# A change to a kernel

A Trainium2 kernel in raw Bass. Each change is traced through the code before it is run; then its result is given, and at the end why.

## The inputs

From the reference program:

~~~python
D_MODEL = 1024
BATCH = 1
SEQ = 256
DEPTH = 2
MEM_LEN = 256
CONV_CH = D_MODEL // 4
CONV_WIDTH = 31
CONV_PAD = (CONV_WIDTH - 1) // 2
DIFF_HEADS = 4
DIFF_W = D_MODEL // 2
DIFF_DV = DIFF_W // DIFF_HEADS
DIFF_DH = DIFF_DV // 2
DIFF_QK_W = DIFF_HEADS * 2 * DIFF_DH
MEM_HEADS = 4
MEM_W = D_MODEL // 4
MEM_DH = MEM_W // MEM_HEADS
MIX_W = CONV_CH + DIFF_W + MEM_W
IN_W = 2 * CONV_CH + 2 * DIFF_QK_W + DIFF_W + MEM_W
D_FF = 4 * D_MODEL
N_BUCKETS = 32
MAX_DISTANCE = 128
Q_BLOCK = 128
ALPHA = (2.0 * DEPTH) ** 0.25
BETA = (8.0 * DEPTH) ** -0.25
LN_EPS = 1e-5
DEPTH_2 = 1
CHUNK = 64
EPS = 1e-6
ATTN_HEADS = 16
HEAD_DIM = 64
Q_RANK = 256
KV_RANK = 128
IDX_HEADS = 16
IDX_DIM = 64
TOPK_MAX = 256
NUM_BUCKETS = 32
D_INNER = 2 * D_MODEL
SSD_HEADDIM = 64
SSD_HEADS = D_INNER // SSD_HEADDIM
SSD_GROUPS = 8
D_STATE = 128
CONV_W = 4
CONV_DIM = D_INNER + 2 * SSD_GROUPS * D_STATE
D_FF_2 = -(-8 * D_MODEL // (3 * 256)) * 256
IN_COLS = int(sum(IN_SIZES))
def setup_inputs(seed=0):
    out = dict(first_inputs(seed))
    for name, value in second_inputs(seed + 1).items():
        if name != "x":
            out[name + "_2"] = value
    return out
def setup_inputs(seed=0):
    import zlib
    import numpy as np
    out = dict(_drawn_inputs(seed))
    spreads = {}
    factors = {'conv_b': 7.12,
     'conv_ln_g': 8.0,
     'conv_ln_b': 8.0,
     'lambda_q1': 3.715,
     'lambda_k1': 3.048,
     'lambda_q2': 4.105,
     'lambda_k2': 4.213,
     'diff_norm_g': 8.0,
     'post_norm_mix_2': 3.797,
     'pre_norm_ffn_2': 2.833,
     'post_norm_ffn_2': 4.113,
     'q_norm_2': 5.859,
     'kv_norm_2': 8.0,
     'rel_bias_2': 4.253,
     'kidx_norm_2': 6.589,
     'conv_b_2': 8.0,
     'd_skip_2': 3.568,
     'ssd_norm_2': 4.002}
    for name, (base, spread) in spreads.items():
        noise = np.random.default_rng([zlib.crc32(name.encode()), seed]).standard_normal(out[name].shape)
        drawn = base * np.exp(spread * noise) if base else spread * noise
        out[name] = __import__('jax').numpy.asarray(drawn.astype(out[name].dtype))
    for name, factor in factors.items():
        out[name] = (out[name] * factor).astype(out[name].dtype)
    return out
~~~

## The kernel

This version passes the check below. Parts that the changes do not touch are left out, as marked.

~~~python
from contextlib import ExitStack
import numpy as np
import concourse.bass as bass
from concourse import mybir
ALU = mybir.AluOpType
ACT = mybir.ActivationFunctionType
F32 = mybir.dt.float32
I32 = mybir.dt.int32
X = mybir.AxisListType.X
P = 128
T = 256
TT = T // P
D = 1024
DC = D // P
DEPTH = 2
FF = 4 * D
FC = FF // P
# ... lines 18 to 22 left out
RING = 3
ACCS = 4
UCOLS = 512
UROWS = 8
LAYER_UNITS = 30
ADA_UP, ADA_DOWN = (1, 3, 5), (0, 2, 4)
LAYER_ACCS = 20
OUT_BANKS = (2, 3, 0, 1)
H, Q = T // 2, UCOLS // 2
UP_UNITS, DOWN_UNITS = FF // UCOLS, 2 * (FF // (UROWS * P))
FFN_UNITS = UP_UNITS + DOWN_UNITS
# ... lines 34 to 40 stand in the diff
SHARED_ROWS = {"emb_ln_g": (0, 8), "emb_ln_b": (8, 8), "ada_b_2": (16, 48), "pre_norm_mix_2": (64, 8),
               "post_norm_mix_2": (72, 8), "pre_norm_ffn_2": (80, 8), "post_norm_ffn_2": (88, 8),
               "q_norm_2": (96, 2), "kv_norm_2": (98, 1), "ssd_norm_2": (99, 16), "c_2": (115, 8)}
def layer_units():
    units = [("w_mem_kv", 0, 8, 0, 512)]
    units += [("w_in", 0, 8, c, min(UCOLS, 2304 - c)) for c in range(0, 2304, UCOLS)]
    units += [("w_out", 0, 8, c, UCOLS) for c in range(0, D, UCOLS)]
    ada = [("ada_w_2", 0, 8, j * UCOLS, UCOLS) for j in range(6)]
    for j in range(UP_UNITS):
        units += [("w_up", 0, 8, j * UCOLS, UCOLS)]
        if j in ADA_UP:
            units += [ada.pop(0)]
    for j in range(DOWN_UNITS):
        units += [("w_down", j // 2 * UROWS, 8, j % 2 * UCOLS, UCOLS)]
        if j in ADA_DOWN:
            units += [ada.pop(0)]
    assert len(units) == LAYER_UNITS
    return units
def ffn_positions():
    names = [u[0] for u in layer_units()]
    return ([n for n, name in enumerate(names) if name in ("w_up", "w_down")],
            [n for n, name in enumerate(names) if name == "ada_w_2"])
# ... lines 63 to 65 left out
HEADS2 = 16
# ... lines 67 to 77 left out
COL_Z, COL_XBC, COL_DT, COL_GA, COL_GB = 464, 2512, 6608, 6640, 7664
def block_units():
    def cols(name, first, n, kn=8):
        return [[(name, 0, kn, c, UCOLS, 0)] for c in range(first, first + n, UCOLS)]
    units = [[("w_in_2", 0, 8, 0, COL_Z, 0)], [("w_uq_2", 0, 2, 0, 2048, 0)], [("w_qidx_2", 0, 2, 0, 1024, 0)]]
# ... lines 83 to 91 left out
BLOCK_UNITS = block_units()
EARLY_BIAS = 3
BIAS_END = (2, 4, 6, 13, 15, 17, 19, 21)
def tail_units():
# ... lines 96 to 98 left out
    for n in range(first_z, len(BLOCK_UNITS)):
        name, k0, kn = BLOCK_UNITS[n][0][:3]
# ... lines 101 to 104 left out
TAIL = tail_units()
# ... lines 106 to 112 left out
    before = 16 * DEPTH * LAYER_UNITS // RING
# ... lines 114 to 125 left out
def build(nc, a, out, stop=None):
    with ExitStack() as ctx:
        def sb(name, shape, dt=F32):
            return ctx.enter_context(nc.sbuf_tensor(name, shape, dt))
        def sem(name):
            return ctx.enter_context(nc.semaphore(name))
        ring = sb("ring", [P, RING, UROWS, UCOLS])
        ident = sb("ident", [P, P])
        sumcol = sb("sumcol", [P, 1])
        ones = sb("ones", [P, 4, P])
        pcol = sb("pcol", [P, 5, P])
# ... lines 137 to 145 left out
        hid = sb("hid", [P, FC, T])
        big = sb("big", [P, 32, T])
        memT, bias1 = big[:, 0:8, :], big[:, 8:16, :]
# ... lines 149 to 151 left out
        small, kz = mid[:, 0:12, :], mid[:, 12:24, :].rearrange("p (j c) t -> p j c t", j=2)
        vm, qmT = small[:, 0:2, :], small[:, 2:4, :]
# ... lines 154 to 164 left out
        diff = sb("diff", [32, P])
        groups = sb("groups", [P, 4, HEADS2])
        tab2 = sb("tab2", [32, HEADS2])
        coef = sb("coef", [P, HEADS2])
# ... lines 169 to 200 left out
        bias2 = hid[:, :, :].rearrange("p (t h) s -> p t h s", t=TT)
        xtok2 = hid[:, 0:16, :].rearrange("p a b -> p (a b)").rearrange("p (t d) -> p t d", t=TT)
        ys = hid[:, 16:32, :]
# ... lines 204 to 210 left out
        otok = hid[:, 16:24, :].rearrange("p a b -> p (a b)").rearrange("p (t d) -> p t d", t=TT)
        mod = sb("mod", [P, DEPTH, 24])
        silc = sb("silc", [P, 2, DC])
# ... lines 214 to 220 stand in the diff
        oneh = hid[0:32, 28:30, :].rearrange("p a b -> p (a b)")
        tab1 = sb("tab1", [32, 4])
        bn = sb("bn", [P, TT, 2, 6])
        mv = sb("mv", [P, TT, 2])
# ... lines 225 to 231 stand in the diff
        ptb = ctx.enter_context(nc.psum_tensor("ptb", [P, 4, P], F32))
        pvw = ctx.enter_context(nc.psum_tensor("pvw", [P, 4, P], F32))
        pvb = pvw[:, 0:2, :]
# ... lines 235 to 237 left out
        def halves3(t, kn):
            return t.rearrange("p a b -> p (a b)")[:, 0:3 * kn * H].rearrange("p (i k t) -> p i k t", i=3, k=kn)
# ... lines 240 to 253 left out
        mix2 = hid[:, 0:8, :]
        smix = hid[:, 8:16, :].rearrange("p a b -> p (a b)").rearrange("p (i k t) -> p i k t", i=4, k=4)
        shid2 = [halves3(b, kn) for b, kn in ((hid[:, 0:6, :], 4), (hid[:, 6:12, :], 4), (hid[:, 24:29, :], 3))]
# ... lines 257 to 260 left out
        gain_diag = hid[:, 28:32, :].rearrange("p a (i n) -> p (a i) n", n=P)
        squared = ysq[:, 0, :]
        ssq, ssum, rdown = dtv[:, 0, 0:8].rearrange("p (t i) -> p t i", t=TT), dtv[:, 1, 0:TT], dtv[:, 1, TT:2 * TT]
        z4 = work[:, 0:8, :].rearrange("p (a b) t -> p a b t", a=2)
# ... lines 265 to 270 stand in the diff
        used = sem("used")
        filled = sem("filled")
        drained = sem("drained")
# ... lines 274 to 277 left out
        le_ready, zeroed = sem("le_ready"), sem("zeroed")
# ... lines 279 to 303 left out
        pos_in, consts2_in, adm_ready = sem("pos_in"), sem("consts2_in"), sem("adm_ready")
# ... lines 305 to 314 left out
        units = layer_units()
        block = ctx.enter_context(nc.Block())
        def rows_of(name, dram):
            return dram.rearrange("(r p) -> r p", p=P)
        SMALL_DMAS = len(LAYER_ROWS) + len(SHARED_ROWS) + 4
# ... lines 320 to 328 stand in the diff
            sp.dma_start(lam[:, :, 2:4], a["k_lam"]).then_inc(lam_in, 16)
            for i, name in enumerate(("lambda_q1", "lambda_k1", "lambda_q2", "lambda_k2")):
                sp.dma_start(lqk[:, i, :], a[name].rearrange("(o l) d -> o (l d)", o=1).broadcast_to([P, DEPTH * 64]))\
                    .then_inc(lam_in, 16)
            for name, (r, n) in SHARED_ROWS.items():
                src = a[name].rearrange("b (r p) -> (b r) p", p=P) if name == "c_2" else a[name].rearrange("(r p) -> r p", p=P)
                sp.dma_start(prow[r:r + n, 2, :], src).then_inc(small_in, 16)
            sp.dma_start(prow[:, 3, :], a["conv_w_2"].rearrange("t (c p) -> (t c) p", p=P)).then_inc(small_in, 16)
            sp.dma_start(prow[0:32, 4, :], a["conv_b_2"].rearrange("(c p) -> c p", p=P)).then_inc(small_in, 16)
            for j in range(2):
# ... lines 339 to 351 stand in the diff
                flat = ring[:, s].rearrange("p k n -> p (k n)")
                for name, k0, kn, c0, cn, at_col in parts:
                    if name == "w_uv_2":
                        sp.dma_start(flat[:, 0:1024].rearrange("p (h d) -> p h d", d=64),
                                     a[name].rearrange("h c d -> c h d")).then_inc(loaded[s], 16)
                        continue
                    src = a[name][k0 * P:(k0 + kn) * P, c0:c0 + cn].rearrange("(k p) n -> p k n", p=P)
                    dst = ring[:, s, 0:kn, at_col:at_col + cn] if cn <= UCOLS else flat[:, 0:kn * cn].rearrange("p (k n) -> p k n", n=cn)
                    sp.dma_start(dst, src).then_inc(loaded[s], 16)
            for n in range(2 * TT):
                h, t = n // 2, n % 2
                sp.wait_ge(out_ready, n + 1)
                sp.dma_start(out[0, t * P:(t + 1) * P, 512 * h:512 * h + 512], otok_h[:, t, h, :]).then_inc(stored, 16)
            sp.wait_ge(stored, 16 * 2 * TT)
        @block.gpsimd
        def _(pool):
            for dst, name in ((tri, "k_tri"), (lo, "k_lo"), (diff, "k_diff"), (tab2, "rel_bias_2")):
                pool.dma_start(dst[:, :], a[name]).then_inc(consts2_in, 16)
            pool.dma_start(groups[:, :, :], a["k_groups"]).then_inc(consts2_in, 16)
            for i, name in enumerate(("dt_bias_2", "a_log_2", "d_skip_2")):
                pool.dma_start(per_head[:, i, :], a[name].rearrange("(o h) -> o h", o=1).broadcast_to([P, SSD_HEADS]))\
                    .then_inc(consts2_in, 16)
            positions = a["positions_2"]
            for g in range(4):
                pool.dma_start(posk[32 * g:32 * g + 32, :], positions[:, 64 * g:64 * g + 64].broadcast_to([32, 64])).then_inc(pos_in, 16)
# ... lines 377 to 384 stand in the diff
                    first = h * P * 2 * T + T - 1 - t * P
                    src = strips[first:first + P * (2 * T - 1)].rearrange("(p j) -> p j", p=P)[:, 0:T]
                    pool.dma_start(bias1[:, h * TT + t, :], src).then_inc(bias_in, 16)
            for l in range(DEPTH):
# ... lines 389 to 391 left out
                for q in range(4):
                    a11, a12 = hid[:, 8 * q:8 * q + 4, 0:H], hid[:, 8 * q + 4:8 * q + 8, 0:H]
                    a21, a22 = hid[:, 8 * q:8 * q + 4, H:T], hid[:, 8 * q + 4:8 * q + 8, H:T]
# ... lines 395 to 419 left out
            for q, kn in enumerate((4, 4, 3)):
                c = 8 * q
                pool.wait_ge(hf_ready, min(4 * q + 4, FC2 // 2))
                token_sums2(44 + 4 * q, hid2[:, c:c + kn, 0:H], hid2[:, c + kn:c + 2 * kn, 0:H], hid2[:, c:c + kn, H:T],
                            hid2[:, c + kn:c + 2 * kn, H:T],
                            shid2[q][:, 0], shid2[q][:, 1], hid2[:, c:c + kn, H:T], shid2[q][:, 2])
        @block.scalar
        def _(act):
            steps = Steps(act, act_seq)
            act.sem_inc(drained, ACCS)
# ... lines 430 to 432 left out
            for name, (r, n) in LAYER_ROWS.items():
                if name == "conv_w":
                    src = a[name].rearrange("l t (c p) -> (t c) l p", p=P)
                else:
                    src = a[name].rearrange("l (r p) -> r l p", p=P)
                act.dma_start(prow[r:r + n, 0:DEPTH, :], src).then_inc(small_in, 16)
            bank = [0]
            def full():
                act.wait_ge(filled, bank[0] + 1)
                bank[0] += 1
                return acc[(bank[0] - 1) % ACCS]
            act.preload_act_table_set("natural_log_exp_and_others")
            for j in range(4):
                b = full()
                act.activation(memT[:, 2 * j:2 * j + 2, :], b[:, :, :], ACT.Copy).then_inc(drained, 1)
# ... lines 448 to 467 stand in the diff
                for i in range(2):
                    c = 2 * j + i
                    ins = act.activation(x[:, c, :], b[:, i, :], ACT.Identity, scale=pcol[:, 2, c:c + 1],
                                         bias=pcol[:, 2, 8 + c:9 + c])
                    ins.then_inc(drained if i else x_ready, 1)
# ... lines 473 to 478 left out
            def weights_back(i, n):
                act.wait_ge(t_full, l * STEPS + i + 1)
                act.activation(pt[:, i % 2, 0:n, :], ptb[:, 0:n, :], ACT.Copy).then_inc(pt_ready, 1)
            def output_back(i):
# ... lines 483 to 487 left out
                else:
                    ins = act.activation(dst, pvb[:, 0, :], ACT.Copy)
# ... lines 490 to 505 left out
            def statistics():
                for i in range(2):
                    act.activation(st[:, i, :], full()[:, 0, :], ACT.Copy).then_inc(drained, 1)
# ... lines 509 to 514 left out
            for l in range(DEPTH):
                bank[0] = 0
                def full():
                    act.wait_ge(filled, l * LAYER_ACCS + HEAD_ACCS + bank[0] + 1)
                    bank[0] += 1
# ... lines 520 to 531 stand in the diff
                    ins = biased(ca[:, i, :], b[:, i, :], i)
                ins.then_inc(drained, 1)
                b = full()
                for i in range(2):
                    ins = act.activation(ce[:, i, :], b[:, i, :], ACT.Exp, bias=lcol[:, i:i + 1], scale=-1.0)
                ins.then_inc(drained, 1)
                for j in range(2):
                    b = full()
                    for i in range(2):
                        ins = biased(qT[:, 2 * j + i, :], b[:, i, :], 4 + 2 * j + i)
                    ins.then_inc(drained, 1)
                for j in range(2):
                    b = full()
                    for i in range(2):
                        c = 2 * j + i
                        for m, half in enumerate((slice(0, 64), slice(64, 128))):
                            ins = act.activation(kz[half, m, c, :], b[half, i, :], ACT.Identity, bias=pc[half, 8 + c:9 + c])
                    ins.then_inc(drained, 1)
                for k in range(STEPS + 2):
                    slot(k)
                    if k < 2:
                        b = full()
                        act.activation(v[:, 2 * k:2 * k + 2, :], b[:, :, :], ACT.Copy).then_inc(drained, 1)
                    elif k < 4:
                        b = full()
                        biased(qmT[:, k - 2, :], b[:, 0, :], 14 + k).then_inc(drained, 1)
                    elif k in (4, 6, 8, 10):
                        h = (k - 4) // 2
                        b = full()
                        act.activation(rst[:, h % 2, :], b[:, 0, :], ACT.Ln, bias=LN_EPS).then_inc(drained, 1)
                        act.wait_ge(drained, l * LAYER_ACCS + HEAD_ACCS + ACCS + bank[0])
                        act.activation(rst[:, h % 2, :], rst[:, h % 2, :], ACT.Exp, scale=-0.5).then_inc(rms_ready, 1)
                    if k == 5:
                        b = full()
                        act.activation(cst[:, 0, :], b[:, 0, :], ACT.Copy).then_inc(drained, 1)
# ... lines 567 to 569 left out
                    if k == 7:
                        b = full()
                        act.activation(cst[:, 1, :], b[:, 0, :], ACT.Ln, bias=LN_EPS).then_inc(drained, 1)
                        act.wait_ge(drained, l * LAYER_ACCS + HEAD_ACCS + ACCS + bank[0])
# ... lines 574 to 593 left out
                def first_bank(g):
                    act.wait_ge(ma_full, GROUPS * l + g + 1)
                    act.wait_ge(mz_free, GROUPS * l + g + 1)
                    act.activation(m13, acc[2 * (1 - g % 2)][:, :, :], ACT.Copy).then_inc(ma_free, 1)
                def hidden(g):
# ... lines 599 to 603 left out
                    act.activation(hid[:, 4 * g:4 * g + 4, :], hid[:, 4 * g:4 * g + 4, :], ACT.Square).then_inc(h_ready, 1)
# ... lines 605 to 611 left out
                act.activation(mod[:, l:l + 1, :].rearrange("p o c -> p (o c)"),
                               ptb[:, 0, 0:24], ACT.Copy).then_inc(ada_back, 1)
# ... lines 614 to 622 left out
            def copied(dst, src, func=ACT.Copy, **more):
                act.activation(dst, src, func, **more).then_inc(drained, 1)
            def own_drain():
                act.wait_ge(drained, DONE + bank[0])
# ... lines 627 to 642 left out
            act.wait_ge(consts2_in, 16 * 8)
# ... lines 644 to 680 left out
            def output_back2(i):
                act.wait_ge(o_full, DEPTH * STEPS + i + 1)
                t, j = i // 8, i % 8
                act.activation(q2[:, 2 * j:2 * j + 2, t * P:(t + 1) * P], pvb[:, :, :], ACT.Copy).then_inc(o_drained, 1)
# ... lines 685 to 739 left out
            def first_bank2(k):
                act.wait_ge(ma_full, TAIL_G + k + 1)
                act.wait_ge(mz_free, TAIL_G + k + 1)
                act.activation(quads[:, 6:8, :], acc[2 * ((k + 1) % 2)][:, :, :], ACT.Copy).then_inc(ma_free, 1)
# ... lines 744 to 752 left out
            def square_z(k):
                act.wait_ge(zy_ready, k + 1)
                act.activation(hid[:, 4 * k:4 * k + 4, :], ys[:, 4 * k:4 * k + 4, :], ACT.Square).then_inc(zsq_ready, 1)
# ... lines 756 to 776 left out
            for j in range(4):
                act.wait_ge(xres_ready, 2 * j + 2)
                act.activation(hid[:, 8 + 2 * j:10 + 2 * j, :], x[:, 2 * j:2 * j + 2, :], ACT.Square).then_inc(xsq_ready, 1)
# ... lines 780 to 804 left out
        def _(dve):
            steps = Steps(dve, dve_seq)
            tt, ts, stt = dve.tensor_tensor, dve.tensor_scalar, dve.scalar_tensor_tensor
            dve.sem_inc(s_free, 2)
# ... lines 809 to 814 stand in the diff
            dve.memset(pre[:, :, :, :], 0.0)
            dve.wait_ge(x_in, 16)
            for t in range(TT):
# ... lines 818 to 820 left out
            for t in range(TT):
                ins = dve.bn_aggr(mv[:, t, :], bn[:, t, :, :].rearrange("p a b -> p (a b)"))
            ins.then_inc(xnorm, 1)
# ... lines 824 to 831 stand in the diff
            steps.sync()
            dve.tensor_reduce(le[:, 0, :, :], lpr[:, :, :].rearrange("p i (l d) -> p i l d", l=DEPTH), X, ALU.add)\
               .then_inc(le_ready, 1)
# ... lines 835 to 841 left out
            steps.link(tt(silc[:, 1, :], silc[:, 0, :], pcol[:, 2, 115:123], ALU.mult))
            def logits(i):
                dve.wait_ge(s_full, l * STEPS + i + 1)
                if i < DIFF_STEPS:
                    bias = bias1[:, i:i + 1, :].broadcast_to([P, 2, T])
# ... lines 847 to 852 left out
            def attention(i, diff=False):
# ... lines 854 to 865 left out
            def ada_sums(j):
                n = ADA_AT[j]
                dve.wait_ge(loaded[n % RING], 16 * (LAYER_UNITS // RING * l + n // RING + 1))
# ... lines 869 to 892 left out
            def normalise(drained_value):
                dve.wait_ge(drained, drained_value)
# ... lines 895 to 908 left out
            def weight_sums(u):
# ... lines 910 to 912 left out
                dve.wait_ge(loaded[n % RING], 16 * (LAYER_UNITS // RING * l + n // RING + 1))
# ... lines 914 to 931 left out
            def combine(g):
# ... lines 933 to 941 left out
                tt(pair01, m13[:, 0:1, :].broadcast_to([P, 2, T]), acc[2 * s + 1][:, :, :], ALU.add).then_inc(mb_free, 1)
                dve.wait_ge(mb_free, before + 3)
                dve.wait_ge(mc_full, before + 1)
                tt(pair23, pair01[:, 1:2, :].broadcast_to([P, 2, T]), scr[s][:, :, :], ALU.add).then_inc(c_step, 1)
# ... lines 946 to 951 left out
            dve.wait_ge(consts2_in, 16 * 8)
# ... lines 953 to 959 left out
            steps.link(dve.tensor_copy(postf[:, :], post[:, :]))
            for t in range(TT):
                steps.mark(ts(adm[:, t, :], posq, postf[:, t:t + 1], None, ALU.is_le))
# ... lines 963 to 976 stand in the diff
                dve.wait_ge(drained, done - 0)
                steps.mark(dve.tensor_copy(pc[:, 0:127], pcol[:, l:l + 1, 0:127].rearrange("p o c -> p (o c)")))
                steps.mark(dve.tensor_copy(lc[:, :], lam[:, l:l + 1, :].rearrange("p o c -> p (o c)")))
                steps.sync()
                steps.mark(ts(lcol[:, 0:2], pc[:, 2:4], -1.0, None, ALU.mult))
                steps.mark(ts(lcol[:, 2:6], pc[:, 12:16], lc[:, 1:2], None, ALU.mult))
                steps.sync()
                ts(lcol[:, 6:7], pc[:, 64:65], lc[:, 2:3], None, ALU.mult).then_inc(cur_ready, 1)
                dve.wait_ge(drained, done + 4)
# ... lines 986 to 990 left out
                for tap in range(1, TAPS):
                    for c in range(2):
                        steps.sync(1)
                        w = pc[:, 65 + 2 * tap + c:66 + 2 * tap + c]
                        ins = stt(cy[:, c, :], upad[:, c, tap:tap + T], w, cy[:, c, :], ALU.mult, ALU.add)
                        if tap == TAPS - 1 and c == 1:
# ... lines 997 to 1002 stand in the diff
                    if k >= 1:
                        attention(k - 1, k - 1 < DIFF_STEPS)
# ... lines 1005 to 1009 left out
                    if k == 5:
                        dve.wait_ge(drained, done + 14)
# ... lines 1012 to 1046 left out
            def bank_out(n):
                dve.wait_ge(drained, DONE + n)
            def times_rstd(dst, src, count):
                dve.wait_ge(rstd_ready, DEPTH + count)
                for j in range(4):
                    pair = slice(2 * j, 2 * j + 2)
                    tt(dst[:, pair, :], src[:, pair, :], over(stw[:, 1, :], 2), ALU.mult).then_inc(yn_ready, 1)
# ... lines 1054 to 1067 left out
            stt(kvn[:, :], kvki[:, 0, :], pcol[:, 2, 98:99], latr[0][:, 1, :], ALU.mult, ALU.mult).then_inc(lat_ready, 1)
            dve.wait_ge(lat_rstd, 2)
            for i in range(2):
                half = slice(64 * i, 64 * i + 64)
# ... lines 1072 to 1075 left out
            def conv2(b2, taps=range(TAPS2)):
                if taps[0] == 0:
                    bank_out(35 + b2)
                for tap in taps:
                    for i in range(2):
                        c = 2 * b2 + i
                        w = pcol[:, 3, 32 * tap + c:32 * tap + c + 1]
                        src = pre[:, b2 % 2, i, tap:tap + T]
# ... lines 1084 to 1108 left out
            def select(t):
# ... lines 1110 to 1112 left out
                src = isc
                for r in range(TOPK // 8):
# ... lines 1115 to 1117 left out
                    src = iwork
# ... lines 1119 to 1202 left out
            def unit_sums(m, t):
                n, k, kn, first, last = TAIL[m]
                w, base = ring[:, n % RING], TAIL_T + 4 * m
                b11, b12, b21, b22 = w[:, 0:kn, 0:Q], w[:, 0:kn, Q:], w[:, kn:2 * kn, 0:Q], w[:, kn:2 * kn, Q:]
                dve.wait_ge(loaded[n % RING], arrived(n))
                if m >= 2 and not TAIL[m - 2][4]:
                    dve.wait_ge(t_free, DEPTH * (DOWN_UNITS - 2) + long_units_before(m - 1))
                tt(t[:, 0, 0:kn], b12, b11, ALU.subtract).then_inc(t_ready, 1)
                tt(b12, b22, b12, ALU.subtract).then_inc(t_ready, 1)
                dve.wait_ge(t_ready, base + 1)
                tt(t[:, 1, 0:kn], b22, t[:, 0, 0:kn], ALU.subtract).then_inc(t_ready, 1)
                dve.wait_ge(t_ready, base + 3)
                tt(t[:, 2, 0:kn], b21, t[:, 1, 0:kn], ALU.subtract).then_inc(t_ready, 1)
            def combine2(k, c11, c12, c21, c22):
# ... lines 1217 to 1224 left out
                tt(flat[:, 2:4, :], flat[:, 1:2, :].broadcast_to([P, 2, T]), scr[s][:, :, :], ALU.add).then_inc(c_step, 1)
# ... lines 1226 to 1238 left out
            def combine2_tokens(k, h):
# ... lines 1240 to 1247 left out
                tt(flat[:, 2:4, :], flat[:, 1:2, :].broadcast_to([P, 2, T]), scr[s][:, :, :], ALU.add).then_inc(c_step, 1)
# ... lines 1249 to 1264 left out
            def gained(k):
                dve.wait_ge(zsq_ready, k + 1)
                for c in range(4 * k, 4 * k + 4):
                    ts(ys[:, c, :], ys[:, c, :], pcol[:, 2, 99 + c:100 + c], None, ALU.mult).then_inc(gy_ready, 1)
# ... lines 1269 to 1283 left out
            def mixed_half(h, i):
                c, half, v = 4 * h, slice(i * H, i * H + H), quads[:, 4 * i:4 * i + 2, :].rearrange("p s (a t) -> p (s a) t", t=H)
                n = 2 * h + i
                tt(v, v, sgb[:, c:c + 4, half], ALU.mult).then_inc(mix_step, 1)
                dve.wait_ge(mix_step, n + 1)
                tt(mix2[:, c:c + 4, half], v, ya[:, c:c + 4, half], ALU.add).then_inc(mix2_ready, 1)
# ... lines 1290 to 1333 left out
            for h in range(2):
                for t in range(TT):
                    dve.wait_ge(filled, HEAD_ACCS + DEPTH * LAYER_ACCS + 85 + 2 + 2 * h + t + 1)
                    dve.tensor_copy(otok_h[:, t, h, :], acc[(85 + 2 + 2 * h + t) % ACCS][:, :, :].rearrange("p a b -> p (a b)"))\
                       .then_inc(drained, 1)
# ... lines 1339 to 1370 left out
        def _(pe):
            bank = [0]
            units_done = [0]
            to_release = [0]
            def mm(dst, w, m, start, stop):
                ins = pe.matmul(dst, w, m, start=start, stop=stop, skip_group_check=True)
                if to_release[0] and not stop:
                    to_release[0] -= 1
                    ins.then_inc(used, 1)
                return ins
            def head_bank():
                b = acc[bank[0] % ACCS]
# ... lines 1383 to 1389 stand in the diff
                for i in range(2):
                    for t in range(TT):
# ... lines 1392 to 1413 stand in the diff
                for i in range(2):
                    for t in range(TT):
                        c = 2 * j + i
                        ins = pe.transpose(b[:, i, t * P:(t + 1) * P], xtok[:, t, c * P:(c + 1) * P], ident[:, :])
                ins.then_inc(filled, 1)
            def scores(i):
# ... lines 1420 to 1422 left out
                for j in range(2):
                    ins = pe.matmul(scr[i % 2][:, j, :], q[:, t * P:(t + 1) * P], kz[:, j, h, :], start=True, stop=True)
                ins.then_inc(s_full, 1)
            def transposes(i, pairs):
                pe.wait_ge(at_ready, l * STEPS + i + 1)
                pe.wait_ge(pt_ready, l * STEPS + i + 1)
                for j in range(pairs):
                    for kt in range(TT):
                        ins = pe.transpose(ptb[:, 2 * j + kt, :], at[:, i % 2, j, kt * P:(kt + 1) * P], ident[:, :])
# ... lines 1432 to 1457 left out
            def product(w, a, dst, first, last, written=None, tokens=False):
                kn = a.shape[1]
# ... lines 1460 to 1470 left out
            def seven(w, t, t_base, group, s, z, z_first, z_wait, a11, a12, a22, s_of, s_sem, s_base, order, first, last,
                      written=(None, None), a22_ready=None, tokens=False):
                kn = a11.shape[1]
                for m in order:
# ... lines 1475 to 1487 left out
                    elif m == "m6":
                        pe.wait_ge(t_ready, t_base + 3)
                        pe.wait_ge(s_sem, s_base + 3)
                        ins = product(t[:, 1, 0:kn], s_of[1], acc[2 * s + 1][:, 1, :], False, last, None, tokens)
                        if last:
                            ins.then_inc(mb_full, 1)
                    elif m == "m5":
# ... lines 1495 to 1498 left out
                        product(t[:, 0, 0:kn], s_of[0], scr[s][:, 1, :], first, last, None, tokens)
                    elif m == "m7":
                        pe.wait_ge(t_ready, t_base + 2)
                        pe.wait_ge(s_sem, s_base + 2)
                        ins = product(w[:, 0:kn, Q:], s_of[2], scr[s][:, 0, :], False, last, None, tokens)
                        if last:
                            ins.then_inc(mc_full, 1)
                    else:
# ... lines 1507 to 1509 left out
                        if z_wait:
                            pe.wait_ge(mz_free, group + 1)
# ... lines 1512 to 1518 stand in the diff
                done = l * LAYER_ACCS + HEAD_ACCS
                def free_bank():
                    pe.wait_ge(drained, done + bank[0] + 1)
                    bank[0] += 1
                    return acc[(bank[0] - 1) % ACCS]
                def ready(n):
                    pe.wait_ge(drained, done + ACCS + n)
                def next_unit():
                    n = units_done[0]
                    pe.wait_ge(loaded[n % RING], 16 * (LAYER_UNITS // RING * l + n // RING + 1))
                    units_done[0] += 1
                    return ring[:, n % RING]
                def features(w, tiles, moving, written=None):
                    for j in range(0, len(tiles), 2):
                        b = free_bank()
                        for i, c in enumerate(tiles[j:j + 2]):
                            for k in range(DC):
                                if written is not None and j == 0 and i == 0:
                                    pe.wait_ge(written[0], written[1] + k + 1)
                                ins = mm(b[:, i, :], w[:, k, c * P:(c + 1) * P], moving[:, k, :], k == 0, k == DC - 1)
                        ins.then_inc(filled, 1)
                def with_residual(t):
                    for c in range(DC):
                        mm(out_bank[t][c // 4][:, c % 4 * P:(c % 4 + 1) * P], y[:, c, t * P:(t + 1) * P], ident[:, :], c % 4 == 0, False)
                def token_tile(t, n, c):
# ... lines 1544 to 1546 left out
                    for i in range(2):
                        ins = mm(out_bank[t][i], mixed[:, c, t * P:(t + 1) * P], ws[i][:, c, :], False, c == 7)
                    if c == 7:
                        ins.then_inc(tok_full, 1)
                def features_back(t, i):
                    pe.wait_ge((ytok_low, ytok_high)[i], TT * l + t + 1)
                    if t:
                        pe.wait_ge((xlow_ready, xhigh_ready)[i], DC * l + 4)
# ... lines 1555 to 1568 stand in the diff
                    features(next_unit(), [0, 1, 2, 3], x)
                    to_release[0] += 1
                for k in range(STEPS + 2):
                    if k == 0:
                        ready(8)
                    if k == 2:
                        ready(10)
                    if k == DIFF_STEPS - 1:
                        ready(12)
                    slot(k)
                    if k < 2:
                        if k == 0:
                            w = next_unit()
                        b = free_bank()
                        for kk in range(DC):
                            ins = mm(b[:, :, :], x[:, kk, k * P:(k + 1) * P], w[:, kk, :], kk == 0, kk == DC - 1)
                        ins.then_inc(filled, 1)
                        if k == 1:
                            to_release[0] += 1
                    elif k < 4:
                        if k == 2:
                            w = next_unit()
                        features(w, [k - 2], x)
                        if k == 3:
                            to_release[0] += 1
                    elif k in (4, 6, 8, 10):
# ... lines 1595 to 1597 left out
                        pe.matmul(b[:, 0, :], ones[:, 2, :], osq, start=True, stop=True).then_inc(filled, 1)
                    if k == 5:
# ... lines 1600 to 1603 left out
                        ins.then_inc(filled, 1)
                    if k == 7:
# ... lines 1606 to 1609 left out
                        ins.then_inc(filled, 1)
# ... lines 1611 to 1635 left out
                def statistics():
# ... lines 1637 to 1641 left out
                    last.then_inc(filled, 1)
                    ins.then_inc(filled, 1)
# ... lines 1644 to 1683 left out
            done = DEPTH * LAYER_ACCS + HEAD_ACCS
            def next_unit():
                n = units_done[0]
                pe.wait_ge(loaded[n % RING], arrived(n))
                units_done[0] += 1
                return ring[:, n % RING]
            def mean_squares(semaphore, first, per, src, chunks, which=0, col=0, b=None, last=True):
# ... lines 1691 to 1696 left out
                if last:
                    ins.then_inc(filled, 1)
                return b
            def mean_squares2(semaphore, first, per, src, chunks, which=0):
# ... lines 1701 to 1704 left out
            def bias_products(ci):
                pe.wait_ge(step_ready, ci + 1)
                for t in range(TT):
# ... lines 1708 to 1712 left out
                    ins.then_inc(filled, 1)
# ... lines 1714 to 1726 left out
            ins.then_inc(filled, 1)
# ... lines 1728 to 1731 left out
            ins.then_inc(filled, 1)
# ... lines 1733 to 1744 left out
            ins.then_inc(filled, 1)
            for n in (16, 8):
                w = next_unit().rearrange("p k n -> p (k n)")
                for j in range(0, n, 2):
# ... lines 1749 to 1753 left out
                    ins.then_inc(filled, 1)
# ... lines 1755 to 1780 left out
            for b2 in range(16):
# ... lines 1782 to 1798 left out
                ins.then_inc(filled, 1)
# ... lines 1800 to 1809 left out
            ins.then_inc(filled, 1)
# ... lines 1811 to 1813 left out
            for j in range(4):
                b = free_bank()
                for h in range(4 * j, 4 * j + 4):
                    half = 64 * (h % 2)
                    ins = mm(b[half:half + 64, h // 2 % 2, :], w[:, 64 * h:64 * h + 64], q2[:, h, :], True, True)
                ins.then_inc(filled, 1)
            to_release[0] += 1
            ready(55)
            for u in range(2):
# ... lines 1823 to 1826 left out
                if u == 0:
# ... lines 1828 to 1831 left out
                    mm(b[:, 1, 0:SSD_HEADS], tri[:, 0:P], da[:, 1, :], False, True).then_inc(filled, 1)
                else:
# ... lines 1834 to 1837 left out
                    ins.then_inc(filled, 1)
            pe.wait_ge(silu_done, 4)
            for t in range(TT):
                for j in range(4):
# ... lines 1842 to 1845 left out
                    ins.then_inc(filled, 1)
            def decay_products(g):
# ... lines 1848 to 1851 left out
                mm(flat[:, T:KEPT], xbc[:, 16 + g, P:T], xbc[:, 24 + g, P:T], True, True).then_inc(cb_full, 1)
# ... lines 1853 to 1861 left out
            for g in range(SSD_GROUPS):
# ... lines 1863 to 1873 left out
                for q in range(4):
                    h = 4 * g + q
                    half = slice(64 * (q % 2), 64 * (q % 2) + 64)
                    mm(b[half, q // 2, :], xtok2[:, 0, 64 * h:64 * h + 64], mat[:, g % 2, q, 0:T], True, False)
                    ins = mm(b[half, q // 2, P:T], xtok2[:, 1, 64 * h:64 * h + 64], mat[:, g % 2, q, T:KEPT], False, True)
                ins.then_inc(filled, 1)
            def tail_unit(m, t, a11, a12, a22, s_of, s_sem, s_base, order, written=(None, None), a22_ready=None, tokens=False):
                n, k, kn, first, last = TAIL[m]
# ... lines 1882 to 1907 left out
            for h in range(2):
# ... lines 1909 to 1912 left out
                ins.then_inc(filled, 1)
            banks = [[free_bank() for _ in range(TT)] for _ in range(2)]
            for c in range(DC):
                pe.wait_ge(xres_ready, c + 1)
                for t in range(TT):
                    flat = banks[c // 4][t][:, :, :].rearrange("p a b -> p (a b)")
                    ins = pe.transpose(flat[:, c % 4 * P:(c % 4 + 1) * P], x[:, c, t * P:(t + 1) * P], ident[:, :])
                    if c % 4 == 3:
                        ins.then_inc(filled, 1)
# ... lines 1922 to 1939 left out
def constants():
    rel = np.arange(-(T - 1), T + 1)
    half, exact = 16, 8
# ... lines 1943 to 1959 left out
    diff = np.zeros((32, 32), np.float32)
# ... lines 1961 to 1984 left out
~~~

## The check

Each version is built for the chip and then run in the instruction-level simulator with its race detector on. The run must end, and the outputs must be finite and agree with the reference within bounds. A version can fail by a data race, a semaphore race, a deadlock, NaN or inf, wrong values, a read of memory that it has not written, or a refusal by the build. The simulator fills memory that was never written with NaN and refuses most reads of bytes that still belong to an earlier tile.

## Change 1, to the kernel above

~~~diff
--- before.py
+++ after.py
@@ -34,7 +34,7 @@
 GROUPS = UP_UNITS + 2
 STEPS = 12
 DIFF_STEPS = 8
-HEAD_ACCS = 16
+HEAD_ACCS = 12
 LAYER_ROWS = {"b_in": (0, 18), "conv_b": (18, 2), "conv_ln_g": (20, 2), "conv_ln_b": (22, 2), "b_out": (24, 8),
               "ln1_g": (32, 8), "ln1_b": (40, 8), "ln2_g": (48, 8), "ln2_b": (56, 8), "diff_norm_g": (64, 1),
               "conv_w": (65, 62)}
@@ -214,7 +214,7 @@
         nm = sb("nm", [P, 2, 2])
         zz = sb("zz", [P, 2, 2])
         rz = sb("rz", [P, 2, 2])
-        prow = small[:, 0:3, :].rearrange("p a (b c) -> p (a b) c", c=P)
+        prow = hid[:, 18:21, :].rearrange("p a (b c) -> p (a b) c", c=P)
         lqk = hid[:, 24:26, :].rearrange("p a b -> p (a b)").rearrange("p (i d) -> p i d", i=4)
         lpr = hid[:, 26, :].rearrange("p (i d) -> p i d", i=2)
         le = sb("le", [P, 2, 2, DEPTH])
@@ -225,7 +225,7 @@
         rs0 = sb("rs0", [P, TT])
         xtok = hid[:, 0:8, :].rearrange("p a b -> p (a b)").rearrange("p (t d) -> p t d", t=TT)
         mtok = hid[:, 8:16, :].rearrange("p a b -> p (a b)").rearrange("p (t d) -> p t d", t=TT)
-        offs = hid[:, 16:24, :].rearrange("p a b -> p (a b)").rearrange("p (h j) -> p h j", h=4)
+        offs = hid[0:4, 16:18, :].rearrange("p a b -> p (a b)")
         strips = nc.dram_tensor("strips", (4 * P * 2 * T + T,), F32).ap()
         acc = [ctx.enter_context(nc.psum_tensor(f"acc{i}", [P, 2, T], F32)) for i in range(ACCS)]
         scr = [ctx.enter_context(nc.psum_tensor(f"scr{i}", [P, 2, T], F32)) for i in range(2)]
@@ -265,6 +265,7 @@
         ms = ptb[:, :, :].rearrange("p a b -> p (a b)")[:, 0:T]
         spare = pt[:, :, :, :].rearrange("p i a b -> p (i a b)").rearrange("p (s n) -> p s n", n=T)
         pair45, m13 = spare[:, 0:2, :], spare[:, 2:4, :]
+        ident_in = sem("ident_in")
         consts_in, x_in, mem_in, small_in, bias_out, bias_in = map(sem, (
             "consts_in", "x_in", "mem_in", "small_in", "bias_out", "bias_in"))
         loaded = [sem(f"loaded{i}") for i in range(RING)]
@@ -320,9 +321,17 @@
         @block.sync
         def _(sp):
             sp.sem_inc(used, RING)
+            def layer_unit(l, n):
+                name, k0, kn, c0, cn = units[n]
+                s = n % RING
+                sp.wait_ge(used, l * LAYER_UNITS + n + 1)
+                whole = a[name].rearrange("k (l n) -> l k n", l=DEPTH) if name == "ada_w_2" else a[name]
+                src = whole[l:l + 1, k0 * P:(k0 + kn) * P, c0:c0 + cn]
+                sp.dma_start(ring[:, s, 0:kn, 0:cn], src.rearrange("o (k p) n -> p (o k) n", p=P)).then_inc(loaded[s], 16)
+            sp.dma_start(ident[:, :], a["k_ident"]).then_inc(ident_in, 16)
+            sp.dma_start(mtok, a["mem"][0].rearrange("(t p) d -> p t d", p=P)).then_inc(mem_in, 16)
+            layer_unit(0, 0)
             sp.dma_start(xtok, a["x"][0].rearrange("(t p) d -> p t d", p=P)).then_inc(x_in, 16)
-            sp.dma_start(mtok, a["mem"][0].rearrange("(t p) d -> p t d", p=P)).then_inc(mem_in, 16)
-            sp.dma_start(ident[:, :], a["k_ident"]).then_inc(consts_in, 16)
             sp.dma_start(ones[:, :, :], a["k_ones"]).then_inc(consts_in, 16)
             sp.dma_start(oneh, a["k_onehot"]).then_inc(consts_in, 16)
             sp.dma_start(tab1[:, :], a["rel_bias"]).then_inc(consts_in, 16)
@@ -339,13 +348,8 @@
                 sp.dma_start(prow[32:33, 4, 64 * j:64 * j + 64], a["kidx_norm_2"].rearrange("(o d) -> o d", o=1))\
                     .then_inc(small_in, 16)
             for l in range(DEPTH):
-                for n, (name, k0, kn, c0, cn) in enumerate(units):
-                    s = n % RING
-                    sp.wait_ge(used, l * LAYER_UNITS + n + 1)
-                    whole = a[name].rearrange("k (l n) -> l k n", l=DEPTH) if name == "ada_w_2" else a[name]
-                    src = whole[l:l + 1, k0 * P:(k0 + kn) * P, c0:c0 + cn]
-                    sp.dma_start(ring[:, s, 0:kn, 0:cn], src.rearrange("o (k p) n -> p (o k) n", p=P))\
-                        .then_inc(loaded[s], 16)
+                for n in range(l == 0, LAYER_UNITS):
+                    layer_unit(l, n)
             for n, parts in enumerate(BLOCK_UNITS):
                 s = n % RING
                 sp.wait_ge(used, DEPTH * LAYER_UNITS + n + 1)
@@ -377,8 +381,9 @@
             pool.dma_start(posq, positions.broadcast_to([P, T])).then_inc(pos_in, 16)
             for t in range(TT):
                 pool.dma_start(post[:, t:t + 1], positions[:, t * P:(t + 1) * P].rearrange("o p -> p o")).then_inc(pos_in, 16)
-            pool.wait_ge(drained, ACCS + 8)
-            pool.dma_start(strips[0:4 * P * 2 * T].rearrange("(h p j) -> p h j", p=P, h=4), offs).then_inc(bias_out, 16)
+            pool.wait_ge(drained, ACCS + 7)
+            pool.dma_start(strips[0:4 * P * 2 * T].rearrange("(h p j) -> h p j", p=P, h=4),
+                           offs.unsqueeze(1).broadcast_to([4, P, 2 * T])).then_inc(bias_out, 16)
             pool.wait_ge(bias_out, 16)
             for h in range(4):
                 for t in range(TT):
@@ -448,20 +453,27 @@
             act.wait_ge(xnorm, 1)
             steps.link(act.activation(rs0[:, :], mv[:, :, 1], ACT.Ln, bias=LN_EPS))
             act.activation(rs0[:, :], rs0[:, :], ACT.Exp, scale=-0.5).then_inc(xnorm_exp, 1)
-            for h in range(4):
-                b = full()
-                act.activation(offs[:, h, :], b[:, :, :], ACT.Copy).then_inc(drained, 1)
+            act.wait_ge(zeroed, 2)
+            b = full()
+            for j, half in enumerate((slice(0, 64), slice(64, 128))):
+                ins = act.activation(kz[half, j, 4:6, :], b[half, :, :], ACT.Copy)
+            ins.then_inc(drained, 1)
+            b = full()
+            act.activation(vm, b[:, :, :], ACT.Copy).then_inc(drained, 1)
+            b = full()
+            act.activation(offs, b[0:4, :, :].rearrange("p a b -> p (a b)"), ACT.Copy).then_inc(drained, 1)
             act.wait_ge(lam_in, 16 * 5)
             act.wait_ge(le_ready, 1)
             act.activation(le[:, 1, :, :], le[:, 0, :, :], ACT.Exp).then_inc(lam_exp, 1)
             b = full()
             act.activation(pcol[:, 0:2, 0:127], b[:, :, 0:127], ACT.Copy).then_inc(drained, 1)
-            for i, n in ((2, 123), (3, 128), (4, 33)):
-                b = full()
-                if i == 4:
-                    act.activation(coef[:, :], b[:, 1, 0:HEADS2], ACT.Copy)
-                act.activation(pcol[:, i, 0:n], b[:, 0, 0:n], ACT.Copy).then_inc(drained, 1)
-            act.wait_ge(drained, ACCS + 10)
+            b = full()
+            act.activation(pcol[:, 2, 0:123], b[:, 0, 0:123], ACT.Copy).then_inc(drained, 1)
+            b = full()
+            act.activation(coef[:, :], b[:, 1, 64:64 + HEADS2], ACT.Copy)
+            act.activation(pcol[:, 4, 0:33], b[:, 1, 0:33], ACT.Copy)
+            act.activation(pcol[:, 3, :], b[:, 0, 0:P], ACT.Copy).then_inc(drained, 1)
+            act.wait_ge(drained, ACCS + 9)
             act.activation(silc[:, 0, :], pcol[:, 2, 115:123], ACT.Exp, scale=-1.0).then_inc(silc_exp, 1)
             for j in range(4):
                 b = full()
@@ -520,12 +532,15 @@
                     return acc[(bank[0] - 1) % ACCS]
                 def biased(dst, src, col):
                     return act.activation(dst, src, ACT.Identity, bias=pc[:, col:col + 1])
-                b = full()
-                for j, half in enumerate((slice(0, 64), slice(64, 128))):
-                    ins = act.activation(kz[half, j, 4:6, :], b[half, :, :], ACT.Copy)
-                ins.then_inc(drained, 1)
-                b = full()
-                act.activation(vm, b[:, :, :], ACT.Copy).then_inc(drained, 1)
+                if l == 0:
+                    bank[0] = 2
+                else:
+                    b = full()
+                    for j, half in enumerate((slice(0, 64), slice(64, 128))):
+                        ins = act.activation(kz[half, j, 4:6, :], b[half, :, :], ACT.Copy)
+                    ins.then_inc(drained, 1)
+                    b = full()
+                    act.activation(vm, b[:, :, :], ACT.Copy).then_inc(drained, 1)
                 act.wait_ge(cur_ready, l + 1)
                 b = full()
                 for i in range(2):
@@ -809,6 +824,8 @@
             dve.sem_inc(mb_free, 2)
             dve.sem_inc(mc_free, 2)
             dve.sem_inc(mz_free, 1)
+            dve.memset(kz[64:128, 0, :, :], 0.0).then_inc(zeroed, 1)
+            dve.memset(kz[0:64, 1, :, :], 0.0).then_inc(zeroed, 1)
             steps.mark(dve.memset(upad[:, :, :], 0.0))
             dve.memset(sumcol[:, :], 1.0)
             dve.memset(kiz[:, :, :], 0.0)
@@ -824,8 +841,6 @@
             dve.wait_ge(xnorm_exp, 1)
             for t in range(TT):
                 ts(xtok[:, t, :], xtok[:, t, :], mv[:, t, 0:1], rs0[:, t:t + 1], ALU.subtract, ALU.mult).then_inc(xtok_ready, 1)
-            dve.memset(kz[64:128, 0, :, :], 0.0).then_inc(zeroed, 1)
-            dve.memset(kz[0:64, 1, :, :], 0.0).then_inc(zeroed, 1)
             dve.wait_ge(lam_in, 16 * 5)
             for i in range(2):
                 steps.mark(tt(lpr[:, i, :], lqk[:, 2 * i, :], lqk[:, 2 * i + 1, :], ALU.mult))
@@ -963,14 +978,13 @@
             for i in range(2):
                 half = slice(64 * i, 64 * i + 64)
                 steps.mark(dve.tensor_copy(dskip[half, :], per_head[half, 2, :].rearrange("p (c i) -> p c i", i=2)[:, :, i]))
-            dve.wait_ge(drained, ACCS + 12)
+            dve.wait_ge(drained, ACCS + 10)
             tt(blk[:, :, :], groups[:, :, :], coef[:, :].unsqueeze(1).broadcast_to([P, 4, HEADS2]), ALU.mult).then_inc(blk_ready, 1)
             def bias_steps(ci):
                 if ci >= EARLY_BIAS:
                     dve.wait_ge(filled, HEAD_ACCS + DEPTH * LAYER_ACCS + BIAS_END[ci - EARLY_BIAS])
                 tt(steps_of[ci % 3], over(posqf[:, :], 8), thr[:, 8 * ci:8 * ci + 8].unsqueeze(2).broadcast_to([P, 8, T]),
                    ALU.is_le).then_inc(step_ready, 1)
-            dve.wait_ge(bias_in, 16 * 8)
             for l in range(DEPTH):
                 done = l * LAYER_ACCS + HEAD_ACCS + ACCS
                 dve.wait_ge(x_ready, DC * l + 4)
@@ -997,6 +1011,8 @@
                             ins.then_inc(conv_done, 1)
                         else:
                             steps.mark(ins)
+                if l == 0:
+                    dve.wait_ge(bias_in, 16 * 8)
                 for k in range(STEPS + 1):
                     if k < STEPS:
                         logits(k)
@@ -1383,7 +1399,7 @@
                 pe.wait_ge(drained, bank[0] + 1)
                 bank[0] += 1
                 return b
-            pe.wait_ge(consts_in, 16 * 4)
+            pe.wait_ge(ident_in, 16)
             pe.wait_ge(mem_in, 16)
             for j in range(4):
                 b = head_bank()
@@ -1392,22 +1408,36 @@
                         c = 2 * j + i
                         ins = pe.transpose(b[:, i, t * P:(t + 1) * P], mtok[:, t, c * P:(c + 1) * P], ident[:, :])
                 ins.then_inc(filled, 1)
-            for h in range(4):
-                b = head_bank()
-                pe.matmul(b[:, :, :], tab1[:, h:h + 1].broadcast_to([32, P]), oneh, start=True, stop=True)\
-                  .then_inc(filled, 1)
+            def memory_unit(w, bank_of):
+                b = bank_of()
+                for i in range(2):
+                    for k in range(DC):
+                        ins = mm(b[:, i, :], w[:, k, i * P:(i + 1) * P], memT[:, k, :], k == 0, k == DC - 1)
+                ins.then_inc(filled, 1)
+                b = bank_of()
+                for t in range(TT):
+                    for k in range(DC):
+                        ins = mm(b[:, t, :], memT[:, k, t * P:(t + 1) * P], w[:, k, 256:512], k == 0, k == DC - 1)
+                ins.then_inc(filled, 1)
+                to_release[0] += 1
+            pe.wait_ge(loaded[0], 16)
+            pe.wait_ge(drained, ACCS + 4)
+            memory_unit(ring[:, 0], head_bank)
+            pe.wait_ge(consts_in, 16 * 3)
+            b = head_bank()
+            pe.matmul(b[0:4, :, :], tab1[:, :], oneh, start=True, stop=True).then_inc(filled, 1)
             pe.wait_ge(small_in, 16 * SMALL_DMAS)
             b = head_bank()
             for i in range(2):
                 ins = pe.transpose(b[:, i, 0:127], prow[0:127, i, :], ident[0:127, 0:127])
             ins.then_inc(filled, 1)
-            for i, n in ((2, 123), (3, 128), (4, 33)):
-                b = head_bank()
-                ins = pe.transpose(b[:, 0, 0:n], prow[0:n, i, :], ident[0:n, 0:n])
-                if i == 4:
-                    pe.wait_ge(consts2_in, 16 * 8)
-                    ins = pe.matmul(b[:, 1, 0:HEADS2], diff[:, :], tab2[:, :], start=True, stop=True)
-                ins.then_inc(filled, 1)
+            b = head_bank()
+            pe.transpose(b[:, 0, 0:123], prow[0:123, 2, :], ident[0:123, 0:123]).then_inc(filled, 1)
+            b = head_bank()
+            pe.transpose(b[:, 0, 0:P], prow[:, 3, :], ident[:, :])
+            pe.transpose(b[:, 1, 0:33], prow[0:33, 4, :], ident[0:33, 0:33])
+            pe.wait_ge(consts2_in, 16 * 8)
+            pe.matmul(b[:, 1, 64:64 + HEADS2], diff[:, :], tab2[:, :], start=True, stop=True).then_inc(filled, 1)
             pe.wait_ge(xtok_ready, TT)
             for j in range(4):
                 b = head_bank()
@@ -1512,7 +1542,6 @@
                         ins = product(t[:, 2, 0:kn], a22, z, z_first, last, None, tokens)
                         ins.then_inc(mz_full if last else t_free, 1)
             usual, opening = ("m1", "m3", "m2", "m6", "m5", "m7", "m4"), ("m1", "m2", "m4", "m5", "m7", "m6", "m3")
-            pe.wait_ge(zeroed, 2)
             for l in range(DEPTH):
                 bank[0] = 0
                 units_done[0] = 0
@@ -1555,14 +1584,10 @@
                     for c in range(4):
                         ins = pe.transpose((back_low, back_high)[i][:, c * P:(c + 1) * P], ytok[:, t, i, c * P:(c + 1) * P], ident[:, :])
                     ins.then_inc((back_low_full, back_high_full)[i], 1)
-                w = next_unit()
-                features(w, [0, 1], memT)
-                b = free_bank()
-                for t in range(TT):
-                    for k in range(DC):
-                        ins = mm(b[:, t, :], memT[:, k, t * P:(t + 1) * P], w[:, k, 256:512], k == 0, k == DC - 1)
-                ins.then_inc(filled, 1)
-                to_release[0] += 1
+                if l == 0:
+                    bank[0], units_done[0] = 2, 1
+                else:
+                    memory_unit(next_unit(), free_bank)
                 pe.wait_ge(x_ready, DC * l + 4)
                 ready(0)
                 for _ in range(3):
~~~

### Trace

1. The diff, in order.
- `HEAD_ACCS` goes from 16 to 12, which shifts every `filled` and `drained` threshold built on it.
- `prow` moves from `small[:, 0:3]` to `hid[:, 18:21]`. `offs` becomes `hid[0:4, 16:18]`.
- Semaphore `ident_in` is added. On SP, `ident`, `mtok` and unit 0 go first, and layer 0 then starts at n = 1.
- Pool waits `ACCS + 7` and writes `strips` from a broadcast of 4 rows.
- ACT's head drains kz/vm, one `offs` bank, and pcol 3 and 4 from one bank. Layer 0 starts with `bank[0] = 2`.
- DVE's `kz` memsets move to its start. The coef wait becomes `ACCS + 10`, and the `bias_in` wait moves to just before the logits of layer 0.
- PE gets `memory_unit` in the head, a 4-row `offs` matmul and merged transposes. `zeroed` is no longer waited for on PE.

2. Do the head banks agree with 12? PE fills mem 4, memory unit 2, `offs` 1, pcol 0:2 1, pcol 2 1, pcol 3/4 with coef 1, x 4: 14 banks. ACT drains 4, 2, 1, 1, 1, 1, 4: 14. Layer 0 begins at `bank[0] = 2`, and 12 + 2 = 14, so its first bank is acc[2], and 14 % 4 = 2. ACT's first `filled` wait in layer 0 is for >= 15. PE's first `free_bank` waits for `drained` >= 15, which is 4 initial plus 11 drains, so the earlier user of acc[2] (bank 10) has been drained. The accumulator numbering agrees.

3. Space in `hid`: xtok 0:8, mtok 8:16, offs 16:18, prow 18:21, lqk 24:26, lpr 26, oneh 28:30. All are disjoint. `prow` had to leave `small` because `vm` is `small[:, 0:2]` and is now written while `prow` is still to be read. The new place closes that.

4. Bias strips. `b[0:4, :, :]` comes from `tab1` [32, 4] against `oneh` [32, 512], giving 4 rows of 512, one bank. The destination view is "h p j", [4, 128, 512], and the source is `offs.unsqueeze(1).broadcast_to([4, P, 2 * T])`, the same shape. Partitions stay in dim 0, and the step of 0 is on a source, which the Trainium skill's DMA page allows. Drain 7 is the `offs` bank, so `ACCS + 7` is right. The moved `bias_in` wait still precedes `logits`, the printed reader of `bias1`.

5. `kz` zeros. DVE increments `zeroed` twice; ACT waits for 2 before it writes `kz[half, j, 4:6, :]`, in partition halves disjoint from the memsets. PE reads `kz` only after waits on `drained`, so the zeros are ordered through ACT. The removed PE wait loses nothing.

6. Head waits. `memory_unit` runs after `loaded[0]` 16 and `drained` 8, when all four memT banks are out. Its `to_release` is spent by the next `mm` that does not stop, in layer 0. Units 1 and 2 pass `used` >= 2 and 3 from the initial 3, so nothing hangs; unit 3 waits for 4. `consts_in` now gets 3 DMAs and PE waits 48. pcol 2 is drain 9, and ACT waits `ACCS + 9`; coef is drain 10, and DVE waits `ACCS + 10`. The three outputs of the last constants bank use columns 0:128, 256:289 and 320:336, each completed by one instruction, so a later start that clears written-bits does not change earlier data.

7. What else did `HEAD_ACCS` stand for? It gives `done`, and PE uses it before reading `x` in layer 0:
`pe.wait_ge(x_ready, DC * l + 4)`, `ready(0)`, then `features(next_unit(), [0, 1, 2, 3], x)`, with `ready(n)` being `pe.wait_ge(drained, done + ACCS + n)`.
Before the change, `ready(0)` was 16 + 4 = 20, that is, all 16 head banks. Now done is 12 and `ready(0)` is 16, only 12 of the 14.

8. Which `x` chunks does 16 cover? ACT writes them by
`ins.then_inc(drained if i else x_ready, 1)`.
Chunk 2j raises `x_ready` and chunk 2j + 1 raises `drained`. The head has drained 10 banks before x, so `drained` is 14.
- j = 0: chunk 0 gives `x_ready` 1, chunk 1 gives `drained` 15.
- j = 1: chunk 2 gives 2, chunk 3 gives 16.
- j = 2: chunk 4 gives 3, chunk 5 gives 17.
- j = 3: chunk 6 gives 4, chunk 7 gives 18.
So `x_ready` 4 means chunk 6 is done, and `drained` 16 means only chunk 3. Chunk 5 lies before chunk 6 on ACT's strict FIFO. Chunk 7 lies after both conditions.

9. Does another wait cover chunk 7? In `features`, the first bank waits for `drained` >= 12 + 2 + 1 = 15, the second for 16, and the third for 17. The first bank's loop runs `for k in range(DC)`, so k = 7 reads `moving[:, 7, :]` = `x[:, 7, :]`. `written` is None here, so there is no per-chunk wait. `next_unit` waits only on `loaded[1]`. The earlier head waits concern banks 9 to 13, the last of them for `drained` >= 14. None names 18. Nothing orders PE's read after ACT's write of `x[:, 7, :]`.

10. Layer 1 differs: `ready(0)` there is 20 + 12 + 4 = 36, a total that includes all 20 layer-0 counts (two of them made in the head). The gap is in layer 0 only. DVE at `done` 16 copies `pcol`, complete at `drained` 14, so that reader is safe; its `done + 4` = 20 is the second bank of layer 0, as before.

11. Weighing. The accounting, aliases and zeroing hold. Renumbering to 12 while the head has 14 banks weakens `ready(0)` by two drains, leaving the last chunk of `x` unordered between ACT and PE. Timing may often let ACT finish before k = 7, but the race detector judges the missing order. A data race on `x[:, 7, :]` in the first `features` call is the expected first failure.

Verdict before the run: it fails with a data race (chance of passing: 6 in 100).

### Result

The version failed with a data race.

~~~text
RaceCondition: Single-core race (core 0)
READ(x) without proper synchronization with prior op WRITE(x) which is Activation instruction #36, but this READ is only synchronized with Activation instructions through #35.
Prior Instruction I-521 : ACT Activation out=[dt.float32@x_set+1792:[[2048, 128], [1, 256]]] in=[dt.float32@acc1_set+256:[[512, 128], [1, 256]], dt.float32@pcol_set+271:[[640, 128], [1, 1]], dt.float32@pcol_set+263:[[640, 128], [1, 1]], 0] func=ActivationFunctionType.Identity  update:S[drained]++1
Current Instruction I-4721 :  PE Matmult out=[dt.float32@acc2_set:[[512, 128], [1, 256]]] in=[dt.float32@x_set+1792:[[2048, 128], [1, 256]], dt.float32@ring_set+7680:[[12288, 128], [1, 128]]] start_tensor_calc=False stop_tensor_calc=True tile_size=(128, 128) tile_position=(0, 0) 
~~~

## Trying a fix

Steps 7 to 9 found it: I-521 writes `x[:, 7, :]` (offset 1792) and raises `drained` to 18; I-4721 reads it with `ready(0)` at 16. Activation #35 fits chunk 6. Layer 0 needs `ready(2)`; `HEAD_ACCS` must stay 12 for the numbering.

~~~diff
--- before.py
+++ after.py
@@ -1590,5 +1590,5 @@
                     memory_unit(next_unit(), free_bank)
                 pe.wait_ge(x_ready, DC * l + 4)
-                ready(0)
+                ready(0 if l else 2)
                 for _ in range(3):
                     features(next_unit(), [0, 1, 2, 3], x)
~~~

In layer 0 the wait becomes 12 + 4 + 2 = 18, exactly the count raised by chunk 7, and the 14 head drains reach it without any layer product, so it cannot hang. Layer 1 keeps 36. No bank or space changes. The printed DVE wait at 16 reads only `pcol`, complete at 14. The remaining risk is a second fault that the first hid, in left-out readers of moved buffers or of `consts_in`. Chance of passing: 84 in 100.

The patched version failed with a data race.

~~~text
RaceCondition: Single-core race (core 0)
READ(x) without proper synchronization with prior op WRITE(x) which is Activation instruction #36, but this READ is only synchronized with Activation instructions through #35.
Prior Instruction I-521 : ACT Activation out=[dt.float32@x_set+1792:[[2048, 128], [1, 256]]] in=[dt.float32@acc1_set+256:[[512, 128], [1, 256]], dt.float32@pcol_set+271:[[640, 128], [1, 1]], dt.float32@pcol_set+263:[[640, 128], [1, 1]], 0] func=ActivationFunctionType.Identity  update:S[drained]++1
[cut]
~~~

### A second try, on top of the first

The first cause was right but its patch fell short: PE now waits for 18 before its first read of `x`, yet another reader likely remains. The message is cut before its Current Instruction. I-521 is again ACT's write of chunk 7, and the reader knows ACT only through #35, chunk 6. The same slip is printed on DVE: `dve.wait_ge(x_ready, DC * l + 4)` gives #35, and `dve.wait_ge(drained, done - 0)` is 16, formerly the whole head, now chunk 3. DVE then raises `cur_ready` and reads no `x` in the printed lines before `done + 4` = 20, so a left-out reader likely takes its order from `cur_ready`, likely on Pool. The DVE wait has to be 18 in layer 0. A Pool wait of `ACCS + 14` before its layer loop covers a Pool reader with its own threshold.

~~~diff
--- before.py
+++ after.py
@@ -391,4 +391,5 @@
                     src = strips[first:first + P * (2 * T - 1)].rearrange("(p j) -> p j", p=P)[:, 0:T]
                     pool.dma_start(bias1[:, h * TT + t, :], src).then_inc(bias_in, 16)
+            pool.wait_ge(drained, ACCS + 14)
             for l in range(DEPTH):
                 pool.wait_ge(cur_ready, l + 1)
@@ -989,5 +990,5 @@
                 done = l * LAYER_ACCS + HEAD_ACCS + ACCS
                 dve.wait_ge(x_ready, DC * l + 4)
-                dve.wait_ge(drained, done - 0)
+                dve.wait_ge(drained, done + (0 if l else 2))
                 steps.mark(dve.tensor_copy(pc[:, 0:127], pcol[:, l:l + 1, 0:127].rearrange("p o c -> p (o c)")))
                 steps.mark(dve.tensor_copy(lc[:, :], lam[:, l:l + 1, :].rearrange("p o c -> p (o c)")))
~~~

Both new waits are for 18, reached by the head alone: it needs the DVE work before the layer loop and Pool's constant loads, all issued earlier, so no circle forms. `cur_ready` then carries chunk 7 to whoever waits for it. Layer 1 keeps its counts. The reader is inferred, since the message is cut; a left-out reader tied to neither path, or another hidden fault, would still fail the run. Chance of passing: 80 in 100.

The patched version passed the check.

The run confirms that the waits of the last version together remove the race; it was not run on a chip. The Pool wait rests on a guess at left-out lines. Beside the DVE hunk it adds no order: Pool's next instruction waits for `cur_ready` 1, which DVE raises only after its own wait for 18. The Pool hunk was not tested alone. The first try's "reads only `pcol`" is false: the lines behind that DVE wait also copy `lam`, and the wait passes its order on through `cur_ready`.

## Why change 1 failed

The rule is in the code: a `drained` threshold built on `HEAD_ACCS` must reach the drain that shows the data of the read that it protects to be written. Two layer-0 counts now lie in the head, so in layer 0 the sum stops two drains short. Before the change both `ready(0)` and DVE's `done - 0` were 20, the whole head with all of `x`.

A wait also orders for others: an engine that waits for DVE's `cur_ready` gets ACT's work only as far as DVE had waited for it. The first patch raised PE's wait alone, and a read of chunk 7 was still unordered, so PE's wait was not the whole fault. That the second reader takes its order from `cur_ready` is likely, not shown: it rests on left-out lines.

The Trainium skill's architecture page calls unsynchronised access to the same memory a real hazard. PE issues seven matmuls before k = 7, but nothing guarantees that ACT has written chunk 7 by then (not run on a chip).

The trace in hindsight. The forecast was right, by the real cause of the first message; steps 7 to 9 decided it. It missed that the same short count sits in DVE's wait. Step 10 calls DVE at `done` 16 safe because it copies `pcol`; that holds for the copy, but the wait likely also serves a later reader of `x` through `cur_ready`, and the first try repeated the omission.

Step 9 has one false count: "The earlier head waits concern banks 9 to 13"; `head_bank` makes one wait for each bank it hands out, 0 to 13. Its last value, `drained >= 14`, is right and the finding stands. Step 10's "second bank of layer 0, as before" is loose: `done + 4` still covers the same `ce` bank, but before the change that was the fourth bank of layer 0.

The patched version settles in the simulator, not on the chip, the closed doubts over `hid`, the strips and `kz`. Step 5's reads in `scores` rested partly on left-out waits.

To carry over. When banks move from a loop body into a prologue and the base constant is renumbered, recount each `base + n` wait on every engine against the drains made before it, down to the last chunk touched by its reader or by any engine that takes its order from that wait.
